# A transformer layer: four parallel mixers, gated merge, feed-forward and embedding gate

A Trainium2 kernel in Tile, and a series of changes to it. Each change is traced through the code, then its result is given.

The kernel streams the weight pieces of `PIECES` through four `raw` tiles, and `split_piece` turns each into a high F32R tile on ScalarE and a low remainder on VectorE, held under tags `wh` and `wl` with five slots each. `step` prefetches pieces, advances the generators in `side`, issues one group of TensorE matmuls into a PSUM bank and evacuates it; `advance("mid")` also runs halfway through the matmuls. Attention heads, gated linear attention, norms and the convolution's closing norm are generators interleaved this way, while `taps` fills spare VectorE time. Most 2 KiB working tiles share tag `u` with 55 slots, and matmul results share eight banks. Semaphores come from tracked tile accesses, and a new tile without a free slot waits until an older tile of its tag is released.

## The inputs

The reference program's inputs, by name, type and shape:

~~~text
x: float32 [1, 512, 1024]
p: float32 [1, 1, 512, 256]
norm1_g: float32 [1, 1024]
w_in: float32 [1, 1024, 5136]
sg_ln_g: float32 [1, 512]
sg_ln_b: float32 [1, 512]
sg_w: float32 [1, 4, 128, 128]
sg_b: float32 [1, 4, 128]
gla_w_a2: float32 [1, 16, 256]
gla_b_a: float32 [1, 256]
gla_norm_g: float32 [1, 512]
att_rel_bias: float32 [1, 8, 320]
conv_dw_w: float32 [1, 31, 512]
conv_dw_b: float32 [1, 512]
conv_ln_g: float32 [1, 512]
conv_ln_b: float32 [1, 512]
w_branch: float32 [1, 4, 512, 1024]
w_gate: float32 [1, 4, 1024, 1024]
b_gate: float32 [1, 4, 1024]
w_out: float32 [1, 1024, 1024]
norm2_g: float32 [1, 1024]
w_ff1: float32 [1, 1024, 4096]
w_ff2: float32 [1, 4096, 1024]
norm3_g: float32 [1, 1024]
w_ple_gate: float32 [1, 1024, 1024]
b_ple_gate: float32 [1, 1024]
w_ple: float32 [1, 256, 1024]
final_g: float32 [1024]
~~~

## The kernel

This version passes the check below.

~~~python
from contextlib import ExitStack
import concourse.bass as bass
import concourse.tile as tile
from concourse import mybir
F32 = mybir.dt.float32
F32R = mybir.dt.float32r
I32 = mybir.dt.int32
AF = mybir.ActivationFunctionType
OP = mybir.AluOpType
PSUM = bass.MemoryType.PSUM
S = 512
D = 1024
BW = 512
EPS = 1e-6
NKD = D // 128
NKB = BW // 128
DFF = 4096
CONV_K = 31
SPLITS = (512, 512, 256, 256, 512, 512, 16, 512, 512, 512, 512, 512)
NAMES = ("sg_u", "sg_v", "g_q", "g_k", "g_v", "g_r", "g_a", "a_q", "a_k", "a_v", "c_a", "c_g")
COL = {}
_o = 0
for _n, _w in zip(NAMES, SPLITS):
    COL[_n] = _o
    _o += _w
VEC = {}
_o = 0
for _n, _w in (("n1", 8), ("n2", 8), ("n3", 8), ("dwb", 4), ("glag", 4), ("clg", 4), ("clb", 4),
               ("bg", 32), ("dww", 4 * CONV_K)):
    VEC[_n] = _o
    _o += _w
NVEC = _o
HALF0 = VEC["glag"]
W_SLOTS = 5
LEAD = 3
RAW = 4
FILL = 0.8
WARM = 4
U_SLOTS = 55
def layout():
    out = []
    tok = lambda n: [("tok", "w_in", COL[n], 512, (2 * i, 2 * i + 1), 1024) for i in range(4)]
    ch = lambda n, m: ("ch", "w_in", COL[n] + 128 * m, 1024)
    out += tok("a_v")
    out += [("gka", i, 816 if i < 2 else 544) for i in range(3)]
    out += tok("g_v")
    for m in range(4):
        out += [ch("a_q", m), ch("a_k", m)]
    for m in range(4):
        out += [ch("c_g", m), ch("c_a", m)]
    out += [ch("g_q", m) for m in range(2)]
    out += [ch("g_r", m) for m in range(4)]
    def branch(n):
        for m in range(8):
            out.append(("gate", n, m, 1024))
            if m % 2 == 0:
                out.append(("br", n, m // 2, 1024))
    branch(2)
    out += tok("sg_v")
    out += [ch("sg_u", m) for m in range(4)]
    branch(1)
    branch(0)
    branch(3)
    out += [("ch", "w_out", 128 * m, 1024) for m in range(8)]
    for g in range(4):
        out += [("ch", "w_ff1", 1024 * g + 128 * m, 1024) for m in range(8)]
        out += [("ff2", g, m, 1024) for m in range(8)]
    for half in range(2):
        out.append(("tok", "w_ple", 512 * half, 512, (0, 1), 1024))
    for half in range(2):
        out += [("tok", "w_ple_gate", 512 * half, 512, (2 * i, 2 * i + 1), 1024) for i in range(4)]
    return out
PIECES = layout()
def build(tc, x, w, vec, wa2, sgw, rows, rb, pt, out):
    nc = tc.nc
    PE, ACT, DVE, POOL = nc.tensor, nc.scalar, nc.vector, nc.gpsimd
    ctx = ExitStack()
    pool = ctx.enter_context(tc.tile_pool(name="sb", bufs=1))
    ppool = ctx.enter_context(tc.tile_pool(name="ps", bufs=1, space=PSUM))
    ctx.enter_context(tc.manual_schedule())
    cnt = [0]
    cost = {"pe": 0.0, "dve": 0.0}
    def name(p):
        cnt[0] += 1
        return f"{p}{cnt[0]}"
    def U(dt=F32, shape=(128, 512)):
        return pool.tile(list(shape), dt, tag="u", bufs=U_SLOTS, name=name("u"))
    def bank():
        return ppool.tile([128, 512], F32, tag="bank", bufs=8, name=name("b"))
    def small(n):
        return pool.tile([128, n], F32, tag=f"s{n}", bufs=8, name=name("s"))
    def size(ap):
        n = 1
        for d in ap.shape[1:]:
            n *= d
        return n
    def tt(o, a, b, op):
        cost["dve"] += 60 + 1.05 * size(o)
        return DVE.tensor_tensor(o, a, b, op=op)
    def stt(o, a, s, b, op0, op1):
        cost["dve"] += 80 + 1.05 * size(o)
        return DVE.scalar_tensor_tensor(o, a, s, b, op0=op0, op1=op1)
    def ts(o, a, s1, s2, op0, op1=None):
        cost["dve"] += 60 + 0.55 * size(o)
        if op1 is None:
            return DVE.tensor_scalar(o, a, s1, None, op0=op0)
        return DVE.tensor_scalar(o, a, s1, s2, op0=op0, op1=op1)
    def copy(o, a, **k):
        return ACT.activation(o, a, AF.Copy, **k)
    def mm(o, l, r, start, stop):
        n = max(size(r), 256)
        cost["pe"] += n / 2.4 * (1 if r.dtype == F32R else 4)
        PE.matmul(o, l, r, start=start, stop=stop)
    def transpose(o, i):
        cost["pe"] += 110
        PE.transpose(o, i, ident)
    def split(src, scale=None, ps=None):
        hi, lo = U(F32R), U(F32R)
        copy(hi, src)
        tt(lo, src, hi.bitcast(F32), OP.subtract)
        return hi, lo
    def splits(srcs):
        his, los = [U(F32R) for _ in srcs], [U(F32R) for _ in srcs]
        for hi, src in zip(his, srcs):
            copy(hi, src)
        for hi, lo, src in zip(his, los, srcs):
            tt(lo, src, hi.bitcast(F32), OP.subtract)
        return list(zip(his, los))
    def col(n, i):
        return vecs[:, VEC[n] + i:VEC[n] + i + 1]
    ident = pool.tile([128, 128], F32, name="ident")
    later = pool.tile([128, 128], F32, name="later")
    jp = pool.tile([128, 128], I32, name="jp")
    mean = pool.tile([128, 128], F32, name="mean")
    ind = pool.tile([128, 2], F32, name="ind")
    ones = pool.tile([128, 1], F32, name="ones")
    mhalf = pool.tile([128, 16], F32, name="mhalf")
    vecs = pool.tile([128, NVEC], F32, name="vecs")
    warm = U()
    raws, parts = {}, {}
    state = {"dma": 0, "split": 0}
    def load_piece():
        j = state["dma"]
        if j >= len(PIECES):
            return
        n = PIECES[j][-1]
        t = pool.tile([128, 1024], F32, tag="raw", bufs=RAW, name=name("raw"))
        for a, b in ((0, 512), (512, n)) if j == 0 else ((0, n),):
            nc.sync.dma_start(t[:, a:b], w[j, :, a:b])
        raws[j] = t
        state["dma"] += 1
    def split_piece(between=None):
        j = state["split"]
        n = PIECES[j][-1]
        t = raws.pop(j)
        hi = pool.tile([128, 1024], F32R, tag="wh", bufs=W_SLOTS, name=name("wh"))
        lo = pool.tile([128, 1024], F32R, tag="wl", bufs=W_SLOTS, name=name("wl"))
        cuts = ((0, 512), (512, n)) if j == 0 else ((0, n),)
        for a, b in cuts:
            if between is not None:
                between()
            copy(hi[:, a:b], t[:, a:b])
            tt(lo[:, a:b], t[:, a:b], hi[:, a:b].bitcast(F32), OP.subtract)
        parts[j] = (hi, lo)
        state["split"] += 1
        load_piece()
    def prefetch(last, lead, most=2):
        k = 0
        while state["split"] < len(PIECES) and state["split"] <= last + lead:
            if state["split"] > last and k >= most:
                break
            split_piece()
            k += 1
    side = []
    filler = []
    def advance(point="start"):
        for e in list(side):
            if e[2] != point:
                continue
            if e[1] > 0:
                e[1] -= 1
                continue
            try:
                r = next(e[0])
                e[1:] = (0, r) if isinstance(r, str) else (r or 0, "start")
            except StopIteration:
                side.remove(e)
    def start(g, wait=0, first=False):
        side.insert(0 if first else len(side), [g, wait, "start"])
    def fill():
        while filler and cost["dve"] < FILL * cost["pe"]:
            try:
                next(filler[0])
            except StopIteration:
                filler.pop(0)
    def step(last, mms, evac, own=True, lead=LEAD):
        prefetch(last, lead)
        advance()
        b = bank() if own else None
        mms(b)
        fill()
        if evac is not None:
            evac(b)
        return b
    def tok_steps(key, pieces, xs, nw, after, counts=None, lead=LEAD, every=None):
        bs = [bank() for _ in range(4)]
        k0 = 0
        for i in range(pieces):
            n = counts[i] if counts else 2
            def mms(_, i=i, n=n, k0=k0):
                for k in range(n):
                    if k == n // 2:
                        advance("mid")
                    for tb in range(4):
                        tok_mm(bs[tb][:, :nw], base[key] + i, k, tb, xs[k0 + k], nw, k0 + k == 0, k0 + k == NKD - 1)
            step(base[key] + i, mms, None, own=False, lead=lead)
            k0 += n
        if every:
            return every(bs)
        for tb in range(4):
            after(tb, bs[tb])
    def ch_mm(b, j, xs, c0=0, width=128):
        hi, lo = parts[j]
        n = len(xs)
        sl = lambda t, k: t[:, k * width + c0:k * width + c0 + 128]
        seq = []
        for k in range(n - 1):
            seq += [(hi, k, 0), (hi, k, 1)]
        seq += [(lo, k, 0) for k in range(n - 1)]
        seq += [(hi, n - 1, 0), (hi, n - 1, 1), (lo, n - 1, 0)]
        for i, (t, k, q) in enumerate(seq):
            if i == len(seq) // 2:
                advance("mid")
            mm(b, sl(t, k), xs[k][q], i == 0, i == len(seq) - 1)
    def tok_mm(o, j, i, tb, xk, nw, first, last, c0=0, cn=None):
        hi, lo = parts[j]
        c = slice(i * nw + c0, i * nw + c0 + (cn or nw))
        t = slice(tb * 128, tb * 128 + 128)
        mm(o, xk[0][:, t], hi[:, c], first, False)
        mm(o, xk[0][:, t], lo[:, c], False, False)
        mm(o, xk[1][:, t], hi[:, c], False, last)
    def power(ms, n):
        r = small(n)
        POOL.tensor_tensor(r, ms, mhalf[:, :n], op=OP.pow)
        return r
    def token_stats(b, ss, n=4, c0=0):
        for tb in range(4):
            mm(b[:, c0 + tb:c0 + tb + 1], ss[:, tb * 128:tb * 128 + 128], ones, True, True)
    def spread(r, c0=0):
        b = bank()
        for tb in range(4):
            transpose(b[:, tb * 128:tb * 128 + 128], r[:, c0 + tb:c0 + tb + 1].to_broadcast([128, 128]))
        return b
    def row(i):
        t = U()
        nc.sync.dma_start(t, bass.AP(tensor=rows.tensor, offset=rows.offset + i * 512, ap=[[0, 128], [1, 512]]))
        return t
    POOL.iota(jp, pattern=[[1, 128]], base=0, channel_multiplier=-1)
    DVE.memset(warm, 0.0)
    ACT.activation(ones, warm[:, 0:1], AF.Exp)
    DVE.memset(ones, 1.0)
    xs_raw = []
    def load_x():
        t = U()
        nc.sync.dma_start(t, x[len(xs_raw)])
        xs_raw.append(t)
    load_x()
    nc.sync.dma_start(vecs, vec)
    load_piece()
    load_x()
    load_x()
    load_piece()
    load_x()
    load_x()
    load_piece()
    load_x()
    load_x()
    load_x()
    load_piece()
    b = bank()
    for i in range(WARM):
        PE.matmul(b[:, 0:256], warm[:, 0:128], warm[:, 0:256], start=True, stop=True)
    DVE.tensor_scalar(ident, jp, 0.0, None, op0=OP.is_equal)
    DVE.memset(mhalf, -0.5)
    base = {}
    j = 0
    for key, n in (("a_v", 4), ("gka", 3), ("g_v", 4), ("qk", 8), ("conv", 8), ("g_q", 2), ("g_r", 4), ("br2", 12),
                   ("sg_v", 4), ("sg_u", 4), ("br1", 12), ("br0", 12), ("br3", 12), ("w_out", 8), ("ff", 64),
                   ("up", 2), ("ple0", 4), ("ple1", 4)):
        base[key] = j
        j += n
    assert j == len(PIECES)
    ss = None
    xg = []
    vb = [bank() for _ in range(4)]
    xn = []
    st = {}
    for k in range(NKD):
        def scaled(k=k):
            hi, lo = U(F32R), U(F32R)
            copy(hi, xs_raw[k], scale=col("n1", k))
            stt(lo, xs_raw[k], col("n1", k), hi.bitcast(F32), OP.mult, OP.subtract)
            xg.append((hi, lo))
        if k == 0:
            scaled()
        if k % 2 == 0 or k > 4:
            split_piece(scaled if k > 4 else None)
        if k and k <= 4 or k > 4 and len(xg) == k:
            scaled()
        sq = U()
        ACT.activation(sq, xs_raw[k], AF.Square)
        if ss is None:
            ss = sq
        else:
            n_ = U()
            POOL.tensor_tensor(n_, ss, sq, op=OP.add)
            ss = n_
        if k == NKD - 1:
            b = bank()
            token_stats(b, ss)
            ms = small(4)
            ts(ms, b[:, 0:4], 1.0 / D, EPS, OP.mult, OP.add)
            r1 = power(ms, 4)
        for tb in range(4):
            tok_mm(vb[tb], k // 2, k % 2, tb, xg[k], 512, k == 0, k == NKD - 1)
        if k == NKD - 2:
            DVE.memset(ind, 0.0)
            DVE.memset(ind[0:64, 0:1], 1.0 / 16)
            DVE.memset(ind[64:128, 1:2], 1.0 / 16)
            DVE.memset(mean, 1.0 / BW)
            DVE.tensor_scalar(later, jp, 0.0, 1.0 / 16, op0=OP.is_lt, op1=OP.mult)
            DVE.memset(later[64:128, 0:64], 0.0)
            ts(vecs[:, HALF0:], vecs[:, HALF0:], 0.5, None, OP.mult)
    av = []
    for tb in range(4):
        av.append([])
        for i in range(2):
            t = U(F32R)
            v = t.rearrange("p (h q d) -> p h q d", h=4, q=2)
            src = vb[tb][:, i * 256:i * 256 + 256].rearrange("p (h d) -> p h d", h=4)
            copy(v[:, :, 0], src, scale=r1[:, tb:tb + 1])
            stt(v[:, :, 1], src, r1[:, tb:tb + 1], v[:, :, 0].bitcast(F32), OP.mult, OP.subtract)
            av[tb].append(t)
    def normalise():
        b = spread(r1)
        r1b = U()
        copy(r1b, b)
        yield
        for k in range(0, NKD, 2):
            ts_ = [U(), U()]
            for i in range(2):
                stt(ts_[i], xs_raw[k + i], col("n1", k + i), r1b, OP.mult, OP.mult)
            xn.extend(splits(ts_))
            yield
    wa2t = pool.tile([33, 256], F32, name="wa2t")
    nc.sync.dma_start(wa2t, wa2)
    pads = []
    gk, gv, gq, gs, yb = [], [], [], [], [None] * 4
    alr = pool.tile([128, 64], F32, name="alr")
    def gla():
        b = bank()
        for tb in range(4):
            transpose(b[0:16, tb * 128:tb * 128 + 128], alr[:, tb * 16:tb * 16 + 16])
        at = U()
        POOL.memset(at[0:32], 0.0)
        copy(at[0:16], b[0:16])
        POOL.memset(at[32:33], 1.0)
        yield
        la = []
        for i in range(2):
            z = bank()
            for q in range(2):
                tb = 2 * i + q
                mm(z[:, q * 256:q * 256 + 256], at[0:33, tb * 128:tb * 128 + 128], wa2t, True, True)
            la.append(z)
        es = []
        for i in range(2):
            e = U()
            ACT.activation(e, la[i], AF.Abs)
            es.append(e)
        for e in es:
            ACT.activation(e, e, AF.Exp, scale=-1.0)
        for i in range(2):
            ACT.activation(es[i], es[i], AF.Ln, bias=1.0)
            stt(es[i], la[i], 0.0, es[i], OP.min, OP.subtract)
        la = es
        yield 1
        kd = []
        tot = bank()
        for i in range(2):
            b = bank()
            mm(b, later, la[i], True, True)
            e = U()
            ACT.activation(e, b, AF.Exp)
            tt(e, e, gk[i], OP.mult)
            kd.append(e)
        for tb in range(4):
            for pr in range(2):
                c = pr * 8 + tb * 2
                mm(tot[:, c:c + 2], la[tb // 2][:, (tb % 2) * 256 + pr * 128:(tb % 2) * 256 + pr * 128 + 128],
                   ind, True, True)
        dec = small(16)
        ACT.activation(dec, tot[:, 0:16], AF.Exp)
        yield 1
        while not pads:
            yield
        sts = []
        for c in range(8):
            tb, r0 = c // 2, 64 * (c % 2)
            b = bank()
            s = U()
            qq = [slice(pr * 256, pr * 256 + 256) for pr in range(2)]
            for pr, q in enumerate(qq):
                mm(b[:, q], kd[tb // 2][r0:r0 + 64, (tb % 2) * 256 + pr * 128:(tb % 2) * 256 + pr * 128 + 128],
                   gv[tb][r0:r0 + 64, q], True, True)
            for pr, q in enumerate(qq):
                if c:
                    stt(s[:, q], sts[-1][:, q], dec[:, pr * 8 + c:pr * 8 + c + 1], b[:, q], OP.mult, OP.add)
                else:
                    copy(s[:, q], b[:, q])
            sts.append(s)
            if c % 2:
                yield
        while len(gs) < 4:
            yield
        sqs, ys = [], []
        for h in range(4):
            pr, r0 = h // 2, 64 * (h % 2)
            o = bank()
            for c in range(8):
                mm(o[:, c * 64:c * 64 + 64], sts[c][r0:r0 + 64, pr * 256 + (h % 2) * 128:pr * 256 + (h % 2) * 128 + 128],
                   gq[pr][r0:r0 + 64, c * 64:c * 64 + 64], True, True)
            q, y = U(), U()
            ACT.activation(q, o, AF.Square)
            stt(y, o, col("glag", h), gs[h], OP.mult, OP.mult)
            sqs.append(q)
            ys.append(y)
            yield
        b = bank()
        for h in range(4):
            token_stats(b, sqs[h], c0=4 * h)
        ms = small(16)
        ts(ms, b[:, 0:16], 1.0 / 128, EPS, OP.mult, OP.add)
        r = power(ms, 16)
        yield 1
        for h in range(4):
            b = spread(r, 4 * h)
            tt(ys[h], ys[h], b, OP.mult)
            yb[h] = split(ys[h])
            if h % 2:
                yield
    start(normalise(), 0)
    def after(tb, b):
        if tb % 2 == 0:
            gk.append(U())
        copy(gk[-1][:, (tb % 2) * 256:(tb % 2) * 256 + 256], b[:, 0:256], scale=r1[:, tb:tb + 1])
        copy(alr[:, tb * 16:tb * 16 + 16], b[:, 256:272], scale=r1[:, tb:tb + 1])
    tok_steps("gka", 3, xg, 272, after, (3, 3, 2))
    start(gla(), 1, True)
    def after(tb, b):
        t = U()
        copy(t, b, scale=r1[:, tb:tb + 1])
        gv.append(t)
    tok_steps("g_v", 4, xg, 512, after)
    xg = xs_raw = None
    qs, ks_, ysum, yc = {}, {}, {}, [None] * 4
    order = (3, 2, 0, 1)
    at_q = {3: (0, 0), 2: (1, 0), 0: (1, 384), 1: (2, 0)}
    at_k = {0: (0, 0), 1: (1, 0), 3: (1, 384), 2: (2, 0)}
    def rel_load(h):
        m = U()
        nc.sync.dma_start(m, bass.AP(tensor=rb.tensor, offset=rb.offset + h * 639, ap=[[1, 128], [1, 512]]))
        rels[h] = m
    rels = {}
    for h in range(2):
        rel_load(h)
    def stacked(b, scale):
        t = pool.tile([128, 2, 512], F32R, tag="stack", bufs=6, name=name("stack"))
        for i in range(2):
            copy(t[0:64, i], b[64 * i:64 * i + 64], scale=scale)
        for i in range(2):
            stt(t[64:128, i], b[64 * i:64 * i + 64], scale, t[0:64, i].bitcast(F32), OP.mult, OP.subtract)
        return t
    def swapped(s):
        t = pool.tile([128, 2, 512], F32R, tag="stack", bufs=6, name=name("stack"))
        POOL.dma_start(t[0:64], s[64:128])
        POOL.dma_start(t[64:128], s[0:64])
        return t
    def head(h):
        hp, r0 = divmod(h, 2)
        r0 *= 64
        if h < 6:
            rel_load(h + 2)
        yield "mid"
        rel = rels.pop(h)
        POOL.memset(rel[0:64, 0:64], -1e30)
        q1, q2, k1 = (t[:, h % 2] for t in (*qs[hp], ks_[hp]))
        p = [U() for _ in range(3)]
        mx, nmx, sm, rc = small(4), small(4), small(4), small(4)
        sc = [bank() for _ in range(3)]
        def rows_of(t, b_):
            i, c = at_q[b_]
            return t[i][:, c:c + 128 * (b_ + 1)]
        for b_ in order:
            o = rows_of(sc, b_)
            n = 128 * (b_ + 1)
            tq = slice(b_ * 128, b_ * 128 + 128)
            mm(o, q1[:, tq], k1[:, 0:n], True, False)
            mm(o, q2[:, tq], k1[:, 0:n], False, True)
        for b_ in order:
            n = 128 * (b_ + 1)
            cost["dve"] += 80 + 1.05 * n
            DVE.tensor_tensor_reduce(out=rows_of(p, b_), in0=rows_of(sc, b_), in1=rel[:, 0:n][:, ::-1],
                                     scale=1.0, scalar=-3e38, op0=OP.add, op1=OP.max,
                                     accum_out=mx[:, b_:b_ + 1])
        ts(nmx, mx, -1.0, None, OP.mult)
        for b_ in order:
            pb = rows_of(p, b_)
            ACT.activation(pb, pb, AF.Exp, bias=nmx[:, b_:b_ + 1], accum_out=sm[:, b_:b_ + 1])
        yield
        DVE.reciprocal(rc, sm)
        for b_ in order:
            pb = rows_of(p, b_)
            ts(pb, pb, rc[:, b_:b_ + 1], None, OP.mult)
        yield
        tp = [bank() for _ in range(3)]
        for jb in (0, 1, 3, 2):
            i, c = at_k[jb]
            for b_ in range(jb, 4):
                transpose(tp[i][:, c + (b_ - jb) * 128:c + (b_ - jb) * 128 + 128],
                          rows_of(p, b_)[:, jb * 128:jb * 128 + 128])
        th, tl = [], []
        for i, n in ((0, 512), (1, 512), (2, 256)):
            hi, lo = U(F32R), U(F32R)
            copy(hi[:, :n], tp[i][:, :n])
            tt(lo[:, :n], tp[i][:, :n], hi[:, :n].bitcast(F32), OP.subtract)
            th.append(hi)
            tl.append(lo)
        yield
        o = bank()
        for jb in range(4):
            i, c = at_k[jb]
            n = 512 - 128 * jb
            v = av[jb][h // 4][:, (h % 4) * 128:(h % 4) * 128 + 128]
            dst = o[:, 128 * jb:512]
            mm(dst, v, th[i][:, c:c + n], jb == 0, False)
            mm(dst, v, tl[i][:, c:c + n], False, jb == 3)
        other = U()
        copy(other[r0:r0 + 64], o[64 - r0:128 - r0])
        if h % 2 == 0:
            ysum[hp] = U()
        y = ysum[hp]
        tt(y[r0:r0 + 64], o[r0:r0 + 64], other[r0:r0 + 64], OP.add)
        if h % 2:
            yc[hp] = split(y)
    j = base["qk"]
    for hp in range(4):
        def evac_q(b, hp=hp):
            t = stacked(b, 0.125)
            qs[hp] = (t, swapped(t))
        def evac_k(b, hp=hp):
            ks_[hp] = stacked(b, 1.0)
            start(head(2 * hp), 0)
            start(head(2 * hp + 1), 1)
        step(j, lambda b, j=j: ch_mm(b, j, xn), evac_q)
        step(j + 1, lambda b, j=j: ch_mm(b, j + 1, xn), evac_k)
        j += 2
    acc = [None] * 4
    yd = []
    def taps():
        for t in range(CONV_K):
            for m in range(4):
                src = pads[m][:, t:t + 512]
                wc = vecs[:, VEC["dww"] + m * CONV_K + t:VEC["dww"] + m * CONV_K + t + 1]
                if t == 0:
                    acc[m] = U()
                    ts(acc[m], src, wc, col("dwb", m), OP.mult, OP.add)
                else:
                    stt(acc[m], src, wc, acc[m], OP.mult, OP.add)
                yield
        start(conv_norm(), 0)
    def conv_norm():
        s01, s23, s = U(), U(), U()
        tt(s01, acc[0], acc[1], OP.add)
        tt(s23, acc[2], acc[3], OP.add)
        tt(s, s01, s23, OP.add)
        yield 1
        b = bank()
        mm(b, mean, s, True, True)
        for m in range(4):
            tt(acc[m], acc[m], b, OP.subtract)
        sq = []
        for m in range(4):
            q = U()
            ACT.activation(q, acc[m], AF.Square)
            sq.append(q)
        s01, s23, s = U(), U(), U()
        tt(s01, sq[0], sq[1], OP.add)
        tt(s23, sq[2], sq[3], OP.add)
        tt(s, s01, s23, OP.add)
        yield 1
        b = bank()
        token_stats(b, s)
        ms = small(4)
        ts(ms, b[:, 0:4], 1.0 / BW, EPS, OP.mult, OP.add)
        r = power(ms, 4)
        yield 1
        b = spread(r)
        rbc = U()
        copy(rbc, b)
        yield
        for m in range(4):
            z, th = U(), U()
            tt(z, acc[m], rbc, OP.mult)
            ts(z, z, col("clg", m), col("clb", m), OP.mult, OP.add)
            ACT.activation(th, z, AF.Tanh)
            y = U()
            stt(y, th, 1.0, z, OP.add, OP.mult)
            yd.append(split(y))
            if m % 2:
                yield
    j = base["conv"]
    for m in range(4):
        hold = {}
        def evac_g(b, hold=hold):
            t = U()
            ACT.activation(t, b, AF.Tanh, scale=0.5)
            hold["t"] = t
        def evac_a(b, hold=hold, m=m):
            t = pool.tile([128, 544], F32, name=f"pad{m}")
            DVE.memset(t[:, 0:CONV_K - 1], 0.0)
            stt(t[:, CONV_K - 1:CONV_K - 1 + 512], hold["t"], 1.0, b, OP.add, OP.mult)
            pads.append(t)
            if m == 3:
                filler.append(taps())
                cost["pe"] = cost["dve"] = 0.0
        step(j, lambda b, j=j: ch_mm(b, j, xn), evac_g)
        step(j + 1, lambda b, j=j: ch_mm(b, j + 1, xn), evac_a)
        j += 2
    for m in range(2):
        def evac(b):
            t = U()
            copy(t, b, scale=0.125)
            gq.append(t)
        j = base["g_q"] + m
        step(j, lambda b, j=j: ch_mm(b, j, xn), evac)
    for m in range(4):
        def evac(b):
            t = U()
            ACT.activation(t, b, AF.Tanh, scale=0.5)
            stt(t, t, 1.0, b, OP.add, OP.mult)
            gs.append(t)
        j = base["g_r"] + m
        step(j, lambda b, j=j: ch_mm(b, j, xn), evac)
    merged = [None] * 8
    def branch(n, key, ready, ys, last=False):
        while side and not ready():
            advance()
            advance("mid")
        j = base[key]
        for m in range(8):
            gj = j + (m // 2) * 3 + (0 if m % 2 == 0 else 2)
            bj = j + (m // 2) * 3 + 1
            gb = step(max(gj, bj), lambda b, gj=gj: ch_mm(b, gj, xn), None)
            def evac(b, m=m, gb=gb):
                th = U()
                ACT.activation(th, gb, AF.Tanh, scale=0.5, bias=col("bg", n * 8 + m))
                if merged[m] is None:
                    merged[m] = U()
                    stt(merged[m], th, 1.0, b, OP.add, OP.mult)
                else:
                    stt(th, th, 1.0, b, OP.add, OP.mult)
                    tt(merged[m], merged[m], th, OP.add)
                if last:
                    hi, lo = U(F32R), U(F32R)
                    copy(hi, merged[m], scale=0.5)
                    stt(lo, merged[m], 0.5, hi.bitcast(F32), OP.mult, OP.subtract)
                    merged[m] = (hi, lo)
            step(max(gj, bj), lambda b, bj=bj, m=m: ch_mm(b, bj, ys, c0=(m % 2) * 128, width=256), evac)
    branch(2, "br2", lambda: yc[3] is not None, yc)
    rowt = [row(i) for i in range(3)]
    sgt = pool.tile([128, 4, 128], F32, name="sgt")
    nc.sync.dma_start(sgt, sgw)
    POOL.memset(sgt[64:128, :, 0:64], 0.0)
    vn, su, ya = [], [], []
    def sg_norm(tb, t):
        bs, ag, sh = small(6), small(2), small(1)
        DVE.bn_stats(bs, t)
        DVE.bn_aggr(ag, bs)
        ts(sh, ag[:, 1:2], EPS, None, OP.add)
        r = power(sh, 1)
        yield
        ts(t, t, ag[:, 0:1], r, OP.subtract, OP.mult)
        POOL.tensor_tensor(t, t, rowt[0], op=OP.mult)
        POOL.tensor_tensor(t, t, rowt[1], op=OP.add)
    def sg_mix():
        yield
        for g in range(4):
            b = bank()
            for tb in range(4):
                mm(b[:, tb * 128:tb * 128 + 128], vn[tb][:, g * 128:g * 128 + 128], sgt[:, g, :], True, True)
            t = U()
            tt(t.rearrange("p (n i) -> p n i", n=4), b.rearrange("p (n i) -> p n i", n=4),
               rowt[2][:, None, g * 128:g * 128 + 128].to_broadcast([128, 4, 128]), OP.add)
            tt(t, t, su[g], OP.mult)
            ya.append(split(t))
            if g % 2:
                yield
    def after(tb, b):
        t = U()
        ACT.activation(t, b, AF.Gelu_apprx_tanh)
        vn.append(t)
        start(sg_norm(tb, t), 0)
    tok_steps("sg_v", 4, xn, 512, after)
    for m in range(4):
        def evac(b, m=m):
            t = U()
            ACT.activation(t, b, AF.Gelu_apprx_tanh)
            su.append(t)
            if m == 3:
                start(sg_mix(), 0)
        j = base["sg_u"] + m
        step(j, lambda b, j=j: ch_mm(b, j, xn), evac)
    branch(1, "br1", lambda: yb[3] is not None, yb)
    branch(0, "br0", lambda: len(ya) == 4, ya)
    xr = []
    def load_residual():
        for m in range(8):
            t = U()
            nc.sync.dma_start(t, x[m])
            xr.append(t)
            yield
    start(load_residual(), 4)
    branch(3, "br3", lambda: len(yd) == 4, yd, last=True)
    hs, hg = [], []
    ssq = {"s": None}
    def add_square(t):
        q = U()
        ACT.activation(q, t, AF.Square)
        if ssq["s"] is None:
            ssq["s"] = q
        else:
            tt(ssq["s"], ssq["s"], q, OP.add)
    def scaled_split(t, g):
        hi, lo = U(F32R), U(F32R)
        copy(hi, t, scale=g)
        stt(lo, t, g, hi.bitcast(F32), OP.mult, OP.subtract)
        return hi, lo
    for m in range(8):
        def evac(b, m=m):
            h = xr[m]
            tt(h, h, b, OP.add)
            hg.append(scaled_split(h, col("n2", m)))
            hs.append(h)
            add_square(h)
        j = base["w_out"] + m
        step(j, lambda b, j=j: ch_mm(b, j, merged), evac)
    rn = {}
    def norm_stats(key, wide):
        b = bank()
        token_stats(b, ssq["s"])
        ms = small(4)
        ts(ms, b[:, 0:4], 1.0 / D, EPS, OP.mult, OP.add)
        r = power(ms, 4)
        ssq["s"] = None
        if not wide:
            rn[key] = r
            return
        yield
        b = spread(r)
        t = U()
        copy(t, b)
        rn[key] = t
    start(norm_stats("n2", True), 1)
    held = []
    def ff_evac(b, ff):
        if "n2" not in rn:
            held.append(b)
            return
        while held:
            ff_one(held.pop(0), ff)
        ff_one(b, ff)
    def ff_one(b, ff):
        a, q = U(), U()
        stt(a, b, 0.0, rn["n2"], OP.max, OP.mult)
        ACT.activation(q, a, AF.Square)
        ff.append(split(q))
    ht = {}
    sums = {}
    def to_tokens(tb, half):
        b = bank()
        for k in range(4):
            transpose(b[:, k * 128:k * 128 + 128], hs[half * 4 + k][:, tb * 128:tb * 128 + 128])
        t = U()
        copy(t, b)
        ht[tb, half] = t
    def first_half():
        for tb in range(4):
            to_tokens(tb, 0)
            yield
    hg3 = []
    ptt, rowp = [], []
    def load_last():
        ts_ = []
        for k in range(2):
            t = U()
            nc.sync.dma_start(t, pt[k])
            ts_.append(t)
        rowp.extend(row(3 + i) for i in range(4))
        yield 1
        for t in ts_:
            ptt.append(split(t))
            yield
    for g in range(4):
        ff = []
        for m in range(8):
            j = base["ff"] + 16 * g + m
            step(j, lambda b, j=j: ch_mm(b, j, hg), lambda b: ff_evac(b, ff))
        if g == 3:
            hg = None
            start(load_last())
        for m in range(8):
            if g == 3 and m == 4:
                start(first_half(), 1)
            def evac(b, m=m):
                tt(hs[m], hs[m], b, OP.add)
                if g == 3:
                    hg3.append(scaled_split(hs[m], col("n3", m)))
                    add_square(hs[m])
            j = base["ff"] + 16 * g + 8 + m
            step(j, lambda b, j=j: ch_mm(b, j, ff), evac)
    start(norm_stats("n3", False), 1)
    ups = {}
    def up(tb, half, pj):
        u = bank()
        for k in range(2):
            tok_mm(u, pj, k, tb, ptt[k], 512, k == 0, k == 1)
        if half == 0:
            t = U()
            copy(t, u)
            u = t
        ups[tb, half] = u
    def gated(half, bs, c=slice(0, 512)):
        n = c.stop - c.start
        zs = {}
        for tb, b in bs:
            z = zs[tb] = U()[:, :n]
            stt(z, b[:, c], rn["n3"][:, tb:tb + 1], rowp[half][:, c], OP.mult, OP.add)
        for tb, _ in bs:
            ACT.activation(zs[tb], zs[tb], AF.Tanh, scale=0.5)
        for tb, _ in bs:
            stt(zs[tb], zs[tb], 1.0, ups[tb, half][:, c], OP.add, OP.mult)
        for tb, _ in bs:
            h = ht[tb, half][:, c]
            stt(h, zs[tb], 0.5, h, OP.mult, OP.add)
            a, e = small(1), small(1)
            q = U()[:, :n]
            ACT.activation(q, h, AF.Square, accum_out=a)
            ts(e, a, 1.0 / D, sums.get(tb, EPS), OP.mult, OP.add)
            sums[tb] = e
        for tb, _ in bs:
            h = ht[tb, half][:, c]
            tt(h, h, rowp[2 + half][:, c], OP.mult)
    def write(tb):
        rf = power(sums[tb], 1)
        for i in range(2):
            o = ht[tb, i]
            if i:
                ts(o, o, rf, None, OP.mult)
            else:
                copy(o, o, scale=rf)
            nc.sync.dma_start(out[0, tb * 128:tb * 128 + 128, i * 512:i * 512 + 512], o)
    def before():
        for tb in range(4):
            up(tb, 0, base["up"])
            yield
    start(before(), 0)
    tok_steps("ple0", 4, hg3, 512, None, lead=4, every=lambda bs: gated(0, list(enumerate(bs))))
    for tb in range(4):
        def mms(b, tb=tb):
            up(tb, 1, base["up"] + 1)
            to_tokens(tb, 1)
            for k in range(NKD):
                tok_mm(b, base["ple1"] + k // 2, k % 2, tb, hg3[k], 512, k == 0, k == NKD - 1)
        def evac(b, tb=tb):
            gated(1, [(tb, b)])
            if tb:
                write(tb - 1)
        if tb < 3:
            step(base["ple1"] + 3, mms, evac)
    up(3, 1, base["up"] + 1)
    to_tokens(3, 1)
    for c in (0, 256):
        b = bank()
        for k in range(NKD):
            tok_mm(b[:, c:c + 256], base["ple1"] + k // 2, k % 2, 3, hg3[k], 512, k == 0, k == NKD - 1, c, 256)
        gated(1, [(3, b)], slice(c, c + 256))
        if c == 0:
            write(2)
    write(3)
    ctx.close()
def kernel(**inputs):
    import numpy as np
    import concourse.bacc as bacc
    from concourse.bass_utils import run_bass_kernel_spmd
    a = {k: np.asarray(v) for k, v in inputs.items()}
    w_in = a["w_in"][0]
    mats = {"w_in": w_in, "w_out": a["w_out"][0], "w_ff1": a["w_ff1"][0], "w_ple": a["w_ple"][0],
            "w_ple_gate": a["w_ple_gate"][0]}
    def parts_first(m):
        return m.reshape(-1, 128, m.shape[1]).transpose(1, 0, 2)
    wp = np.zeros((len(PIECES), 128, 1024), np.float32)
    gka = parts_first(np.concatenate([w_in[:, COL["g_k"]:COL["g_k"] + 256], w_in[:, COL["g_a"]:COL["g_a"] + 16]], 1))
    for j, e in enumerate(PIECES):
        if e[0] == "tok":
            _, m, c, n, ks, _ = e
            t = parts_first(mats[m][:, c:c + n])[:, ks[0]:ks[-1] + 1]
        elif e[0] == "ch":
            _, m, c, _ = e
            t = parts_first(mats[m][:, c:c + 128])
        elif e[0] == "gka":
            t = gka[:, 3 * e[1]:3 * e[1] + 3]
        elif e[0] == "gate":
            t = parts_first(a["w_gate"][0, e[1]][:, e[2] * 128:e[2] * 128 + 128])
        elif e[0] == "br":
            t = parts_first(a["w_branch"][0, e[1]][:, e[2] * 256:e[2] * 256 + 256])
        else:
            t = parts_first(a["w_ff2"][0][e[1] * 1024:e[1] * 1024 + 1024, e[2] * 128:e[2] * 128 + 128])
        t = t.reshape(128, -1)
        wp[j, :, :t.shape[1]] = t
    cols = lambda v: v.reshape(-1, 128).T
    vec = np.concatenate([cols(a["norm1_g"][0]), cols(a["norm2_g"][0]), cols(a["norm3_g"][0]),
                          cols(a["conv_dw_b"][0]), cols(a["gla_norm_g"][0]), cols(a["conv_ln_g"][0]),
                          cols(a["conv_ln_b"][0]), cols(a["b_gate"][0]),
                          a["conv_dw_w"][0].T.reshape(4, 128, CONV_K).transpose(1, 0, 2).reshape(128, -1)], 1)
    wa2 = np.zeros((33, 256), np.float32)
    wa2[:16] = a["gla_w_a2"][0]
    wa2[32] = a["gla_b_a"][0]
    arrays = {
        "x": a["x"][0].T.reshape(8, 128, S),
        "w": wp,
        "vec": vec,
        "wa2": wa2,
        "sgw": a["sg_w"][0].transpose(2, 0, 1),
        "rows": np.concatenate([a["sg_ln_g"][0], a["sg_ln_b"][0], a["sg_b"][0].reshape(-1), a["b_ple_gate"][0],
                                a["final_g"]]).reshape(7, 512),
        "rb": np.pad(a["att_rel_bias"][0], ((0, 0), (64, 255)), mode="edge"),
        "pt": a["p"][0, 0].T.reshape(2, 128, S),
    }
    arrays = {k: np.ascontiguousarray(v) for k, v in arrays.items()}
    nc = bacc.Bacc("TRN2", target_bir_lowering=False, num_devices=1)
    args = [nc.dram_tensor(k, v.shape, F32, kind="ExternalInput").ap() for k, v in arrays.items()]
    args.append(nc.dram_tensor("out", (1, S, D), F32, kind="ExternalOutput").ap())
    with tile.TileContext(nc) as tc:
        build(tc, *args)
    r = run_bass_kernel_spmd(nc, [arrays], core_ids=[0])
    return r.results[0]["out"]
~~~

## The check

Each version is built for the chip and then run in the instruction-level simulator with its race detector on. The run must end, and the outputs must be finite and agree with the reference within bounds. A version can fail by a data race (a PSUM bank conflict among them), a semaphore race, a deadlock, NaN or inf, wrong values, a read of memory that it has not written, or a refusal by the build. The simulator fills memory that was never written with NaN and refuses most reads of bytes that still belong to an earlier tile. Tile gives a tile its slot at its first write; tiles of one tag take their slots in the order in which the code first writes them, while other ready work may be reordered; a deadlock over slots is found when the kernel is built.

## Change 1, to the kernel above

~~~diff
--- before.py
+++ after.py
@@ -193,8 +193,13 @@
                 next(filler[0])
             except StopIteration:
                 filler.pop(0)
+    now = [None]
+    def middle():
+        advance("mid")
+        prefetch(*now[0])
     def step(last, mms, evac, own=True, lead=LEAD):
-        prefetch(last, lead)
+        prefetch(last, 0)
+        now[0] = (last, lead)
         advance()
         b = bank() if own else None
         mms(b)
@@ -210,7 +215,7 @@
             def mms(_, i=i, n=n, k0=k0):
                 for k in range(n):
                     if k == n // 2:
-                        advance("mid")
+                        middle()
                     for tb in range(4):
                         tok_mm(bs[tb][:, :nw], base[key] + i, k, tb, xs[k0 + k], nw, k0 + k == 0, k0 + k == NKD - 1)
             step(base[key] + i, mms, None, own=False, lead=lead)
@@ -230,7 +235,7 @@
         seq += [(hi, n - 1, 0), (hi, n - 1, 1), (lo, n - 1, 0)]
         for i, (t, k, q) in enumerate(seq):
             if i == len(seq) // 2:
-                advance("mid")
+                middle()
             mm(b, sl(t, k), xs[k][q], i == 0, i == len(seq) - 1)
     def tok_mm(o, j, i, tb, xk, nw, first, last, c0=0, cn=None):
         hi, lo = parts[j]
@@ -423,30 +428,37 @@
                 yield
         while len(gs) < 4:
             yield
-        sqs, ys = [], []
-        for h in range(4):
-            pr, r0 = h // 2, 64 * (h % 2)
-            o = bank()
-            for c in range(8):
-                mm(o[:, c * 64:c * 64 + 64], sts[c][r0:r0 + 64, pr * 256 + (h % 2) * 128:pr * 256 + (h % 2) * 128 + 128],
-                   gq[pr][r0:r0 + 64, c * 64:c * 64 + 64], True, True)
-            q, y = U(), U()
-            ACT.activation(q, o, AF.Square)
-            stt(y, o, col("glag", h), gs[h], OP.mult, OP.mult)
-            sqs.append(q)
-            ys.append(y)
+        on = []
+        for tb in range(4):
+            o = [bank(), bank()]
+            for c in (2 * tb, 2 * tb + 1):
+                for h in range(4):
+                    pr, r0 = h // 2, 64 * (h % 2)
+                    mm(o[h % 2][64 * (c % 2):64 * (c % 2) + 64, pr * 128:pr * 128 + 128],
+                       gq[pr][r0:r0 + 64, c * 64:c * 64 + 64],
+                       sts[c][r0:r0 + 64, pr * 256 + (h % 2) * 128:pr * 256 + (h % 2) * 128 + 128], True, True)
+            q, t = U(), U()
+            ms = small(4)
+            for i in range(2):
+                ACT.activation(q[:, i * 256:i * 256 + 256], o[i][:, :256], AF.Square)
+            cost["dve"] += 600
+            DVE.tensor_reduce(ms, q.rearrange("p (h e) -> p h e", h=4), axis=mybir.AxisListType.X, op=OP.add)
+            ts(ms, ms, 1.0 / 128, EPS, OP.mult, OP.add)
+            r = power(ms, 4)
+            for i in range(2):
+                tt(t[:, i * 256:i * 256 + 256].rearrange("p (h e) -> p h e", h=2),
+                   o[i][:, :256].rearrange("p (h e) -> p h e", h=2),
+                   r[:, 2 * i:2 * i + 2, None].to_broadcast([128, 2, 128]), OP.mult)
+            on.append(t)
             yield
-        b = bank()
-        for h in range(4):
-            token_stats(b, sqs[h], c0=4 * h)
-        ms = small(16)
-        ts(ms, b[:, 0:16], 1.0 / 128, EPS, OP.mult, OP.add)
-        r = power(ms, 16)
         yield 1
         for h in range(4):
-            b = spread(r, 4 * h)
-            tt(ys[h], ys[h], b, OP.mult)
-            yb[h] = split(ys[h])
+            b = bank()
+            for tb in range(4):
+                transpose(b[:, tb * 128:tb * 128 + 128], on[tb][:, ((h % 2) * 2 + h // 2) * 128:][:, :128])
+            y = U()
+            stt(y, b, col("glag", h), gs[h], OP.mult, OP.mult)
+            yb[h] = split(y)
             if h % 2:
                 yield
     start(normalise(), 0)
@@ -514,10 +526,11 @@
                                      scale=1.0, scalar=-3e38, op0=OP.add, op1=OP.max,
                                      accum_out=mx[:, b_:b_ + 1])
         ts(nmx, mx, -1.0, None, OP.mult)
+        yield
         for b_ in order:
             pb = rows_of(p, b_)
             ACT.activation(pb, pb, AF.Exp, bias=nmx[:, b_:b_ + 1], accum_out=sm[:, b_:b_ + 1])
-        yield
+        yield "mid"
         DVE.reciprocal(rc, sm)
         for b_ in order:
             pb = rows_of(p, b_)
@@ -848,6 +861,9 @@
             stt(z, b[:, c], rn["n3"][:, tb:tb + 1], rowp[half][:, c], OP.mult, OP.add)
         for tb, _ in bs:
             ACT.activation(zs[tb], zs[tb], AF.Tanh, scale=0.5)
+        if half and c.start == 0:
+            for tb, _ in bs:
+                tt(ht[tb, 0], ht[tb, 0], rowp[2], OP.mult)
         for tb, _ in bs:
             stt(zs[tb], zs[tb], 1.0, ups[tb, half][:, c], OP.add, OP.mult)
         for tb, _ in bs:
@@ -856,11 +872,10 @@
             a, e = small(1), small(1)
             q = U()[:, :n]
             ACT.activation(q, h, AF.Square, accum_out=a)
+            if half:
+                tt(h, h, rowp[3][:, c], OP.mult)
             ts(e, a, 1.0 / D, sums.get(tb, EPS), OP.mult, OP.add)
             sums[tb] = e
-        for tb, _ in bs:
-            h = ht[tb, half][:, c]
-            tt(h, h, rowp[2 + half][:, c], OP.mult)
     def write(tb):
         rf = power(sums[tb], 1)
         for i in range(2):
~~~

This change moves lead prefetching to mid-step, makes the GLA output token-major with transposes back, re-stages `head`, and reorders the final row scaling in `gated`. Two things are to be checked: whether the column block of `on` transposed for each `h` is the one its matmuls filled, and whether `middle()` leaves every `wh`/`wl` piece split before its matmuls and unreplaced until they finish.

The matmuls for head `h` write `o[h % 2]` at column `pr * 128` with `pr = h // 2`, and `t[:, i * 256:i * 256 + 256]` takes `o[i][:, :256]`. Columns 0, 128, 256 and 384 of `on[tb]` therefore hold heads 0, 2, 1 and 3. The offset `((h % 2) * 2 + h // 2) * 128` is 0, 256, 128 and 384 for `h` from 0 to 3, so every transposed block is head `h`. Four matmuls share each bank, all with `start` set; the Trainium skill's page "PSUM — Partial Sum Buffer" says that this clears status bits and not data, so earlier blocks survive.

`prefetch(last, 0)` loops while `state["split"] <= last`, so each piece is split before `mms(b)`. `middle()` then splits at most two more pieces, as far as `last + lead`. The widest window with `LEAD = 3` is a `branch` gate step with `last = gj + 1`: pieces `gj` to `gj + 4`, five against `W_SLOTS = 5`. In `ple0`, `lead=4` asks for more while the `up` pieces are held, but a split without a slot waits for matmuls that read only pieces already split. They finish, release the slot, and no circle forms. The re-staged `head` still has its transposes two step starts after its scores, and `gated` still scales each half of `ht` once, between its square and `write`.

Verdict: it passes the check.

Result: the version passed the check.

## Change 2, on top of change 1

~~~diff
--- before.py
+++ after.py
@@ -455,7 +455,7 @@
         for h in range(4):
             b = bank()
             for tb in range(4):
-                transpose(b[:, tb * 128:tb * 128 + 128], on[tb][:, ((h % 2) * 2 + h // 2) * 128:][:, :128])
+                transpose(b[:, tb * 128:tb * 128 + 128], on[tb][:, h * 128:h * 128 + 128])
             y = U()
             stt(y, b, col("glag", h), gs[h], OP.mult, OP.mult)
             yb[h] = split(y)
~~~

This change makes the transposes that return the GLA output to channel-major take columns `h * 128` of each `on[tb]`. Two things are to be checked: whether the block at `h * 128` holds head `h` as the matmuls into `o[h % 2]` and the copies into `t` placed it, and whether `col("glag", h)` and `gs[h]` multiply the same head as the transposed block.

The matmuls for head `h` write `o[h % 2]` at column `pr * 128` with `pr = h // 2`. Heads 0 and 2 fill columns 0 and 128 of `o[0]`, and heads 1 and 3 fill columns 0 and 128 of `o[1]`. The `tt` into `t` places `o[i][:, :256]` at column `i * 256`, so `on[tb]` holds heads 0, 2, 1 and 3 at columns 0, 128, 256 and 384. The slice `h * 128:h * 128 + 128` reads column 128 for `h = 1`, which is head 2, and column 256 for `h = 2`, which is head 1.

`gs` is appended in the order of the `g_r` pieces, so `gs[h]` and `col("glag", h)` belong to head `h`. `yb[1]` becomes head 2's normalised output under head 1's gain and gate, and `yb[2]` the reverse, for all 512 tokens. Every element is written, finite and correctly ordered, so nothing stops the run. `branch(1, "br1", ...)` contracts these swapped blocks with the weight rows of the other head, the sums enter every `merged[m]`, and the output values are wrong.

Verdict: it gives wrong values.

Result: the version gave wrong values.

~~~text
output 0 (1, 512, 1024): relative error 4.601e-01 (under 2e-2 is asked for); farthest at (0, 417, 775): 2.546677589416504 for -0.14222899079322815
~~~

## Change 3, to the kernel above

~~~diff
--- before.py
+++ after.py
@@ -193,8 +193,13 @@
                 next(filler[0])
             except StopIteration:
                 filler.pop(0)
+    now = [None]
+    def middle():
+        prefetch(*now[0])
+        advance("mid")
     def step(last, mms, evac, own=True, lead=LEAD):
-        prefetch(last, lead)
+        prefetch(last, 0)
+        now[0] = (last, lead)
         advance()
         b = bank() if own else None
         mms(b)
@@ -210,7 +215,7 @@
             def mms(_, i=i, n=n, k0=k0):
                 for k in range(n):
                     if k == n // 2:
-                        advance("mid")
+                        middle()
                     for tb in range(4):
                         tok_mm(bs[tb][:, :nw], base[key] + i, k, tb, xs[k0 + k], nw, k0 + k == 0, k0 + k == NKD - 1)
             step(base[key] + i, mms, None, own=False, lead=lead)
@@ -230,7 +235,7 @@
         seq += [(hi, n - 1, 0), (hi, n - 1, 1), (lo, n - 1, 0)]
         for i, (t, k, q) in enumerate(seq):
             if i == len(seq) // 2:
-                advance("mid")
+                middle()
             mm(b, sl(t, k), xs[k][q], i == 0, i == len(seq) - 1)
     def tok_mm(o, j, i, tb, xk, nw, first, last, c0=0, cn=None):
         hi, lo = parts[j]
@@ -514,10 +519,11 @@
                                      scale=1.0, scalar=-3e38, op0=OP.add, op1=OP.max,
                                      accum_out=mx[:, b_:b_ + 1])
         ts(nmx, mx, -1.0, None, OP.mult)
+        yield
         for b_ in order:
             pb = rows_of(p, b_)
             ACT.activation(pb, pb, AF.Exp, bias=nmx[:, b_:b_ + 1], accum_out=sm[:, b_:b_ + 1])
-        yield
+        yield "mid"
         DVE.reciprocal(rc, sm)
         for b_ in order:
             pb = rows_of(p, b_)
~~~

This change moves lead prefetching from the start of a step to its middle, ahead of the mid-point advance, and divides `head` at the exponentials differently. Two things are to be checked: whether each `wh`/`wl` piece is split before its first matmul and kept until its last, and whether two heads in flight under the new yields leave `u`, `s4` and `bank` slots that later first writes can obtain.

`step` calls `prefetch(last, 0)`, which splits through `last` before `mms(b)`; `middle()` adds at most two pieces, up to `last + lead`. The widest window with `LEAD = 3` is a `branch` gate step with `last = gj + 1`: pieces `gj` to `gj + 4`, five for `W_SLOTS = 5`. In `ple0`, with `lead=4` and the `up` pieces held, a split without a slot waits for matmuls that read only pieces already split, so they release it.

Heads run one step apart. Head `h` writes `p` at one middle and its transposes read it two step starts later, so two heads hold `p` and one holds `th` and `tl`. In code order that stretch is fullest in the middle of the eighth `qk` step: 16 `xn`, 8 `av`, 4 `gv`, 2 `kd`, 6 `p`, 6 `th` and `tl`, 2 `yc`, `ysum[1]` and `rel` of heads 5 to 7, 48 of 55. Tag `s4` holds at most `sm` and `rc` of one head beside `mx` and `nmx` of the next, four of 8. Each stage drains its banks before it yields: three beside the step's own, four of 8.

Verdict: it passes the check.

Result: the version passed the check.

## Change 4, on top of change 3

~~~diff
--- before.py
+++ after.py
@@ -519,11 +519,9 @@
                                      scale=1.0, scalar=-3e38, op0=OP.add, op1=OP.max,
                                      accum_out=mx[:, b_:b_ + 1])
         ts(nmx, mx, -1.0, None, OP.mult)
-        yield
         for b_ in order:
             pb = rows_of(p, b_)
             ACT.activation(pb, pb, AF.Exp, bias=nmx[:, b_:b_ + 1], accum_out=sm[:, b_:b_ + 1])
-        yield "mid"
         DVE.reciprocal(rc, sm)
         for b_ in order:
             pb = rows_of(p, b_)
~~~

This change removes two yields from `head`, so scores, exponentials, reciprocal and normalisation are all issued at one mid-step point. Two things are to be checked: whether `sm` and `p` are complete before `DVE.reciprocal` and the scaling read them, and whether the earlier issue of the transposes into `tp` and of the later tiles leaves `bank` and `u` slots obtainable in code order.

The four `ACT.activation` calls run over `order = (3, 2, 0, 1)`, each writing `rows_of(p, b_)` and column `b_` of `sm`. `DVE.reciprocal(rc, sm)` follows them in code and reads all four columns. Waits come from tracked accesses to `sm`, so VectorE waits for all four ScalarE instructions, and each `ts(pb, pb, rc[:, b_:b_ + 1], None, OP.mult)` depends on `rc` and on the exponential over its own rows. The yields only chose where code was issued.

`p` now lives from one middle to the next step's start, so one head holds 3 `p` tiles while the previous one holds 6 `th` and `tl`. In code order the heads' stretch is fullest in the middle of the seventh `qk` step: 16 `xn`, 8 `av`, 4 `gv`, 2 `kd`, 3 `p`, 6 `th` and `tl`, 2 `yc`, `ysum[1]` and `rel` of heads 4 to 6, 45 of 55. At a step's start `o` is read out before the next head's three `tp` banks are written, and at a middle three `sc` banks stand beside the step's own, four of 8. Every first write finds a released slot.

Verdict: it passes the check.

Result: the version passed the check.
